# A change to a kernel

A Trainium2 kernel in raw Bass. Each change is traced through the code before it is run; then its result is given, and at the end why.

## The inputs

From the reference program:

~~~python
D_MODEL = 1024
BATCH = 1
SEQ = 256
DEPTH = 2
N_A_LAYERS = DEPTH // 2
N_B_LAYERS = DEPTH - N_A_LAYERS
POOL_WINDOWS = (2, 4, 8, 16)
N_POOL_GROUPS = len(POOL_WINDOWS)
POOL_GROUP = D_MODEL // N_POOL_GROUPS
N_HEADS = 16
QK_NOPE_DIM = 128
QK_ROPE_DIM = 64
QK_DIM = QK_NOPE_DIM + QK_ROPE_DIM
V_DIM = 128
Q_LORA_RANK = 256
KV_LORA_RANK = 128
ROPE_THETA = 10000.0
Q_BLOCK = 128
D_FF = 2816
RMS_EPS = 1e-6
N_EVEN = (DEPTH + 1) // 2
N_ODD = DEPTH // 2
N_NORMS = 6
D_FF_2 = ((8 * D_MODEL // 3 + 127) // 128) * 128
FFN_RES = 0.5
SB_HEADS = 8
SB_HEAD_DIM = 64
SB_WIDTH = SB_HEADS * SB_HEAD_DIM
SB_BLOCK = 128
CONV_CH = D_MODEL // 2
CONV_WIDTH = 31
EVEN_IN = 3 * SB_WIDTH + 2 * CONV_CH
EVEN_OUT = SB_WIDTH + CONV_CH
GLA_HEADS = 4
GLA_KEY = D_MODEL // 2
GLA_VAL = D_MODEL
GLA_DK = GLA_KEY // GLA_HEADS
GLA_DV = GLA_VAL // GLA_HEADS
GATE_RANK = 16
GATE_TAU = 16.0
GLA_CHUNK = 64
ODD_IN = 2 * GLA_KEY + 2 * GLA_VAL + GATE_RANK
NORM_EPS = 1e-6
def setup_inputs(seed=0):
    out = dict(first_inputs(seed))
    for name, value in second_inputs(seed + 1).items():
        if name != "x":
            out[name + "_2"] = value
    return out
def setup_inputs(seed=0):
    import zlib
    import numpy as np
    out = dict(_drawn_inputs(seed))
    spreads = {}
    factors = {'ffn_pre_norm': 2.786,
     'ffn_post_norm': 3.488,
     'kv_in_norm': 7.073,
     'ckv_norm': 7.119,
     'q_lora_norm': 8.0,
     'conv_ln_b_2': 3.471,
     'gla_b_gate_2': 8.0}
    for name, (base, spread) in spreads.items():
        noise = np.random.default_rng([zlib.crc32(name.encode()), seed]).standard_normal(out[name].shape)
        drawn = base * np.exp(spread * noise) if base else spread * noise
        out[name] = __import__('jax').numpy.asarray(drawn.astype(out[name].dtype))
    for name, factor in factors.items():
        out[name] = (out[name] * factor).astype(out[name].dtype)
    return out
~~~

## The kernel

This version passes the check below. Parts that the changes do not touch are left out, as marked.

~~~python
import concourse.bass as bass
from concourse import mybir
from contextlib import ExitStack
P = 128
TOKENS, D, F = 256, 1024, 2816
TT = TOKENS // P
KD = D // P
NF = F // P
HEADS, ROPE, NOPE = 16, 64, 128
GROUP = 4
SB_PAIRS = 4
CONV_W, CONV_TILES = 31, 4
PE_TAPS = (0, 3, 3, 3)
POOL_REACH = 2 * P
# ... lines 15 to 29 left out
NCOL = _at
ROW_USERS = ("pool", "final", "ffn4", "hyb", "ffn5", "ffn6", "gla", "ffn7")
def stage_plan(stages):
    plan, at = [], dict(a=0, b=0, update=0, norm=0, square=0, xt=0, ffn=0, row=0, y=0, scaled=0, deferred=0, turned=0)
    for kind, i in stages:
        name = kind + str(i) if kind == "ffn" else kind
        second = kind in ("hyb", "gla") or (kind == "ffn" and i >= 4)
        reuse = bool(plan) and plan[-1]["kind"] == "kv"
# ... lines 38 to 61 left out
def build(nc, wa, wb, x, cols_in, rows_in, ident_in, trig_in, pool_in, penal_in, sb_in, gla_in, gate_in, taps_in,
# ... lines 63 to 67 left out
    kinds = [s["kind"] for s in plan]
    ctx = ExitStack()
    with ctx:
        def sb(name, shape, dt=f32):
            return ctx.enter_context(nc.sbuf_tensor(name, shape, dt))
        def sem(name):
            return ctx.enter_context(nc.semaphore(name))
        rawA = [sb(f"rawA{i}", [P, 2048]) for i in range(2)]
        rawB = [sb(f"rawB{i}", [P, 1024]) for i in range(2)]
        hiA = [sb(f"hiA{i}", [P, 2048], f32r) for i in range(2)]
        loA = [sb(f"loA{i}", [P, 2048], f32r) for i in range(2)]
# ... lines 79 to 81 left out
        xs = sb("xs", [P, TT, D])
# ... lines 83 to 90 left out
        cols = sb("cols", [P, NCOL])
        ident = sb("ident", [P, P])
# ... lines 93 to 109 left out
        X = ctx.enter_context(nc.psum_tensor("X", [P, 4, 512], f32))
# ... lines 111 to 143 left out
        pool_c = rg.take(4 * (POOL_REACH + P))
        def pool_m(t):
            return (pool_c[:, 0:4 * POOL_REACH], pool_c[:, 4 * POOL_REACH:])[t]
        def pool_s(t):
            return xs[:, t, 0:4 * (POOL_REACH, P)[t]]
        rg = Region()
        kv_sq, kv_r, kv_n = (rg.take(TOKENS) for _ in range(3))
# ... lines 151 to 200 left out
        g_v = rg.take(2, D)
        g_r = rg.take(2, D)
        g_gate = g_sm[:, 0:4, :].rearrange("p a b -> p (a b)")
        g_lr = g_sm[:, 4:6, :].rearrange("p a b -> p (a b)")
        g_abs = g_e.rearrange("p a b -> p (a b)")
        g_exp = g_xq.rearrange("p a b -> p (a b)")
        g_ln = g_xk.rearrange("p a b -> p (a b)")
# ... lines 208 to 216 stand in the diff
        ms_done, eps_done, rstd_done = sem("ms_done"), sem("eps_done"), sem("rstd_done")
        ln_eps = sem("ln_eps")
        sum_eps = sem("sum_eps")
# ... lines 220 to 257 left out
        def tap(c, j):
            w = COL["conv_w"] + CONV_W * c + j
            return s_pad[:, c, j:j + TOKENS], cols[:, w:w + 1]
# ... lines 261 to 273 left out
        def wait_h(engine, s, t, half=1):
            if s["update"] == 0:
                engine.wait_ge(x_loaded[t], 16)
# ... lines 277 to 282 stand in the diff
                if not first:
                    sp.wait_ge(a_lo, n - 1)
                sp.dma_start(rawA[p][:, :], wa[n]).then_inc(a_loaded[p], 16)
            def load_B(n, p, first=False):
# ... lines 287 to 305 stand in the diff
                            load_A(a + p + 2 * j, (a + p) % 2)
                            load_B(b + p + 2 * j, (b + p) % 2)
                elif s["kind"] == "mla":
                    load_A(a, a % 2)
                    for g in range(4):
                        load_A(a + 1 + g, (a + 1 + g) % 2)
                        load_B(b + g, (b + g) % 2)
                    for n in range(a + 5, a + 13):
                        load_A(n, n % 2)
                elif s["kind"] == "gla":
                    for n in range(a, a + 16):
                        load_A(n, n % 2)
                        if n == a:
                            load_B(b, b % 2)
                else:
                    for n in range(a, a + A_TILES[s["kind"]]):
                        load_A(n, n % 2)
            for t in range(TT):
                sp.wait_ge(h_done, 4 * (total["update"] - 1) + 2 * t + 2)
                sp.dma_start(out[t], h[:, t, :]).then_inc(out_done, 16)
            sp.wait_ge(out_done, 32)
        @block.gpsimd
        def _(pool):
            nc.gpsimd.memset(minus_half[:, :], -0.5).then_inc(half_set, 1)
            nc.gpsimd.memset(flag[:, 0:1], 0.0).then_inc(a_free, 2)
            nc.gpsimd.memset(flag[:, 1:2], 0.0).then_inc(b_free, 2)
            pool.wait_ge(half_set, 1)
            def load_row(r):
                user = [s for s in plan if s["name"] == ROW_USERS[r]]
                if not user:
                    return
                if r >= 2:
                    before = [s for s in plan if s["name"] == ROW_USERS[r - 2]][0]
# ... lines 339 to 349 stand in the diff
                    nc.gpsimd.tensor_tensor(rstd[:, n:n + 1], ms_eps[:, n:n + 1], minus_half[:, :],
                                            ALU.pow).then_inc(rstd_done, 1)
                def powers(lo, hi):
# ... lines 353 to 366 left out
                elif not s["reuse"]:
                    sum_power(s["norm"], s["square"] + 2)
                    if s["kind"] == "pool":
# ... lines 370 to 375 stand in the diff
                    if k not in kinds:
                        continue
                    pool.wait_ge(h_done, 4 * s["update"])
                    if k == "mla":
                        pool.dma_start(trig, trig_in).then_inc(phase_loaded[k], 16)
                        pool.dma_start(mask_r[:, :], penal_in).then_inc(phase_loaded[k], 16)
                        nc.gpsimd.tensor_copy(ident_r[:, :], ident[:, :]).then_inc(m_set, 1)
                        nc.gpsimd.memset(k_rope.rearrange("p a b -> p (a b)"), 0.0).then_inc(m_set, 1)
                    if k == "hyb":
                        pool.dma_start(s_const, sb_in).then_inc(phase_loaded[k], 16)
                        pool.dma_start(s_taps, taps_in).then_inc(taps_loaded, 16)
                        nc.gpsimd.memset(s_q.rearrange("p a b c -> p (a b c)"), 0.0).then_inc(s_zeroed, 1)
                        pool.wait_ge(phase_loaded[k], 16)
                        nc.gpsimd.tensor_copy(mask_r[:, :], s_pen).then_inc(s_zeroed, 1)
                    if k == "gla":
                        pool.dma_start(arena[:, 0:20 * P], gla_in).then_inc(phase_loaded[k], 16)
                        pool.dma_start(g_gate, gate_in).then_inc(phase_loaded[k], 16)
                        pool.dma_start(g_ng, rows_in[8:9, 0:GLA_DV].partition_broadcast(P)
                                       ).then_inc(phase_loaded[k], 16)
# ... lines 395 to 415 left out
                if s["name"] in ROW_USERS:
                    r = ROW_USERS.index(s["name"])
# ... lines 418 to 420 left out
        def _(act):
# ... lines 422 to 426 left out
            def split_A(n, p, part=None):
                if isinstance(n, int) and n >= NA:
                    return
                if part != 1 or isinstance(n, int) and n == 0:
                    act.wait_ge(a_loaded[p], loads(n, p))
                    act.wait_ge(a_free, n + 1)
                cut = slice(0, 2 * D) if part is None else slice(D * part, D * part + D)
# ... lines 434 to 439 stand in the diff
                nc.scalar.activation(hiB[p][:, :], rawB[p][:, :], ACT.Copy).then_inc(b_hi, 1)
            def mean_square(n, src, junk, scale, part=0):
                nc.scalar.activation(junk, src, ACT.Square, scale=scale,
                                     accum_out=ms[:, n, part:part + 1]).then_inc(ms_done, 1)
            def norm_in(s):
                if not s["reuse"]:
                    for t in range(TT):
                        for half in range(2):
                            wait_h(act, s, t, half)
                            mean_square(s["norm"] + t, h[:, t, HALF[half]], Y[:, 2 * t + half, :], D ** -0.5, half)
            def xt_hi(s, gain):
                for k in range(KD):
                    if s["reuse"]:
# ... lines 453 to 455 left out
                        act.wait_ge(xt_psum, KD * s["turned"] + (k + 1 if k < 4 else KD))
                    if k >= 6:
# ... lines 458 to 463 stand in the diff
                        wait_y(act, s, t, half)
                        if t:
                            act.wait_ge(ms_done, s["square_post"] + half + 1)
                        junk = (act_s, act_h)[half].rearrange("p a b -> p (a b)")
                        mean_square(s["norm_post"] + t, Y[:, 2 * t + half, :], junk, D ** -0.5, half)
            def ffn(s):
# ... lines 470 to 478 stand in the diff
                    split_A(a + 1, (a + 1) % 2)
# ... lines 480 to 500 stand in the diff
                        act.wait_ge(gate_scaled, NF * s["deferred"] + 1 + f)
                        nc.scalar.activation(act_s[:, p, :], act_s[:, p, :], ACT.Silu).then_inc(silu_done, 1)
# ... lines 503 to 508 stand in the diff
                    nc.scalar.activation(act_hh[:, p, :], act_h[:, p, :], ACT.Copy).then_inc(prod_hi, 1)
                    if not first:
                        split_A(a + 2 + f, (a + p) % 2)
                step(0, 0, first=True)
# ... lines 513 to 523 left out
            def latent(s):
                norm_in(s)
                xt_hi(s, "kv")
                xt_hi(plan[plan.index(s) + 1], "ffn2")
# ... lines 528 to 531 left out
            def latent_root():
                act.wait_ge(kv_root, 1)
                nc.scalar.activation(kv_r, Y[:, 1, 0:TOKENS], ACT.Copy).then_inc(kv_root_out, 1)
            def latent_hi():
                act.wait_ge(ckv_normed, 1)
                nc.scalar.activation(ckvh[:, :], kv_n, ACT.Copy).then_inc(ckv_hi, 1)
            def mla(s):
# ... lines 539 to 542 left out
                def values(g):
                    for t in range(TT):
                        act.wait_ge(mproj_psum, 8 * g + 1 + t)
                        nc.scalar.activation(m_v[:, g % 2, t, :], X[:, t, :], ACT.Copy
# ... lines 547 to 551 left out
                for k in range(2):
                    act.wait_ge(cq_t, k + 1)
                    nc.scalar.activation(cqh[:, k, :], X[:, 2 + k, 0:TOKENS], ACT.Copy,
                                         scale=cols[:, COL["q_lora"] + k:COL["q_lora"] + k + 1]).then_inc(cq_hi, 1)
                def projections(g, head=None):
# ... lines 557 to 559 left out
                    for i in range(GROUP):
# ... lines 561 to 565 left out
                        nc.scalar.activation(m_qk[:, g % 2, i, :], X[:, i % 2, :], ACT.Copy
# ... lines 567 to 579 left out
                def copy_pt(i):
# ... lines 581 to 583 left out
                    nc.scalar.activation(m_pt[:, i % 2, :], p_bank(i)[:, 0:384], ACT.Copy).then_inc(mpt_done, 1)
                def out_hi(i):
                    act.wait_ge(mo_psum, i + 1)
                    nc.scalar.activation(oh(i), o_bank(i), ACT.Copy).then_inc(mo_hi, 1)
# ... lines 588 to 612 left out
            def hyb(s):
# ... lines 614 to 621 left out
                def taps_in_place(c):
                    act.wait_ge(taps_psum, c)
                    nc.scalar.activation(s_acc[:, c, :], pair_bank(c)[:, 0:TOKENS], ACT.Identity,
                                         bias=cols[:, COL["conv_b"] + c:COL["conv_b"] + c + 1]).then_inc(taps_done, 1)
                def pair_in(p):
# ... lines 627 to 631 left out
                    nc.scalar.activation(s_k[:, p, :], bank[:, TOKENS:512], ACT.Copy).then_inc(sqk_done, 1)
# ... lines 633 to 652 left out
                def pair_hi(p):
                    act.wait_ge(so_psum, 2 * p + 2)
                    nc.scalar.activation(xh[:, p, :], Y[:, 2 + p % 2, 0:TOKENS], ACT.Copy).then_inc(cat_hi, 1)
                def value_in(t):
                    act.wait_ge(sv_psum, t + 1)
                    nc.scalar.activation(s_v[:, t, :], Y[:, t, :], ACT.Copy).then_inc(sv_done, 1)
# ... lines 659 to 704 left out
                for c in range(CONV_TILES):
                    act.wait_ge(sxn_done, c + 1)
                    nc.scalar.activation(s_cs[:, c, :], s_xn[:, c, :], ACT.Silu,
                                         scale=cols[:, COL["ln_g"] + c:COL["ln_g"] + c + 1],
                                         bias=cols[:, COL["ln_b"] + c:COL["ln_b"] + c + 1]).then_inc(scs_done, 1)
                    if c % 2:
                        for b_ in (c - 1, c):
                            act.wait_ge(scs_done, b_ + 1)
                            nc.scalar.activation(xh[:, 4 + b_, :], s_cs[:, b_, :], ACT.Copy).then_inc(cat_hi, 1)
# ... lines 714 to 716 left out
            def gla(s):
# ... lines 718 to 720 left out
                def head_in(i):
                    act.wait_ge(gqk_psum, i + 1)
                    nc.scalar.activation(g_qk[:, i, 0:TOKENS], X[:, i, 0:TOKENS], ACT.Copy, scale=float(P) ** -0.5)
                    nc.scalar.activation(g_qk[:, i, TOKENS:512], X[:, i, TOKENS:512], ACT.Copy).then_inc(gqk_done, 1)
                split_B(s["b"], s["b"] % 2)
                act.wait_ge(phase_loaded["gla"], 48)
                nc.scalar.activation(g_levels, g_level, ACT.Copy).then_inc(level_done, 1)
# ... lines 728 to 730 left out
                nc.scalar.activation(g_lr[0:32, :], Y[0:32, 0, 0:TOKENS], ACT.Identity,
                                     bias=cols[0:32, COL["bias_row"]:COL["bias_row"] + 1]).then_inc(glr_done, 1)
                head_in(1)
                split_A(a + 3, (a + 3) % 2)
                for t in range(TT):
                    act.wait_ge(ggate_psum, t + 1)
                    sl = slice(512 * t, 512 * t + 512)
                    nc.scalar.activation(g_abs[:, sl], Y[:, 1 + t, :], ACT.Abs).then_inc(g_chain, 1)
                for t in range(TT):
                    sl = slice(512 * t, 512 * t + 512)
# ... lines 741 to 743 left out
                for t in range(TT):
                    sl = slice(512 * t, 512 * t + 512)
# ... lines 746 to 748 left out
                for t in range(TT):
                    act.wait_ge(ggl_done, t + 1)
                    nc.scalar.activation(g_gl[:, t, :], g_glf[:, t, :], ACT.Copy).then_inc(ggl_hi, 1)
# ... lines 752 to 755 left out
                def cross(i):
                    act.wait_ge(gcross_psum, i + 1)
                    nc.scalar.activation(g_cross[:, i, :], X[:, 0, 0:P], ACT.Copy).then_inc(gcross_done, 1)
                for u in range(8):
# ... lines 760 to 767 left out
                    if u == 1:
                        for t in range(TT):
                            act.wait_ge(gv_psum, t + 1)
                            nc.scalar.activation(g_v[:, t, :], y_tile(t), ACT.Copy).then_inc(gv_done, 1)
# ... lines 772 to 785 left out
                def cat_parts(i):
                    for k in (2 * i, 2 * i + 1):
                        act.wait_ge(gcat_psum, i + 1)
                        nc.scalar.activation(xh[:, k, :], x_pair(k), ACT.Copy).then_inc(cat_hi, 1)
# ... lines 790 to 801 left out
                for n in range(a + 14, a + 17):
                    split_A(n, n % 2)
# ... lines 804 to 810 stand in the diff
                else:
# ... lines 812 to 818 stand in the diff
                if now:
                    dve.wait_ge(vec_chain, chain[0])
            def split_A(n, p):
                if isinstance(n, int) and n >= NA:
                    return
                dve.wait_ge(a_hi, n + 1)
                nc.vector.tensor_tensor(loA[p][:, :], rawA[p][:, :], hiA[p][:, :].bitcast(f32),
                                        ALU.subtract).then_inc(a_lo, 1)
            def split_B(n, p):
                dve.wait_ge(b_hi, n + 1)
                nc.vector.tensor_tensor(loB[p][:, :], rawB[p][:, :], hiB[p][:, :].bitcast(f32),
                                        ALU.subtract).then_inc(b_lo, 1)
# ... lines 831 to 835 left out
            def norm_in(s, dst=None, src=None):
                for t in range(TT):
# ... lines 838 to 841 left out
                    nc.vector.tensor_scalar((dst or diag)(t), src(t) if src else ident[:, :], rstd[:, n:n + 1],
                                            None, ALU.mult).then_inc(diag_done, 1)
            def xt_lo(s, gain):
                for k in range(KD):
                    dve.wait_ge(xh_done, KD * s["xt"] + k + 1)
                    nc.vector.scalar_tensor_tensor(tokens_l(s)[:, k, :], x_slot(k),
# ... lines 848 to 853 stand in the diff
                return row_gain[r % 2]
            def update(s, factor):
                if not s["second"]:
                    for t in range(TT):
                        for half in range(2):
                            cut = HALF[half]
                            wait_y(dve, s, t, half)
                            nc.vector.scalar_tensor_tensor(h[:, t, cut], Y[:, 2 * t + half, :], factor, h[:, t, cut],
# ... lines 862 to 865 left out
                def weighted(t, half):
                    cut = HALF[half]
                    dve.wait_ge(ms_done, s["square_post"] + 2 * t + half + 1)
                    link(nc.vector.scalar_tensor_tensor(xs[:, t, cut], Y[:, 2 * t + half, :], factor, gain[:, cut],
                                                        ALU.mult, ALU.mult), now=False)
                def add(t, half):
                    cut, n = HALF[half], s["norm_post"] + t
                    dve.wait_ge(vec_chain, chain0 + 2 * t + half + 1)
                    dve.wait_ge(rstd_done, n + 1)
                    nc.vector.scalar_tensor_tensor(h[:, t, cut], xs[:, t, cut], rstd[:, n:n + 1], h[:, t, cut],
# ... lines 876 to 881 left out
                weighted(1, 1)
                add(1, 0)
# ... lines 884 to 902 stand in the diff
                    for t in range(TT):
                        add_eps(s["norm"] + t, s["square"] + t + 1, halves=False)
                def step(f, p, first=False, last=False):
                    split_B(b + f, (b + p) % 2)
                    up = X[:, 2 * p + 1, 0:TOKENS]
                    if s["late"]:
                        if first:
# ... lines 910 to 917 left out
                    if first and s["reuse"]:
# ... lines 919 to 924 left out
                    nc.vector.tensor_tensor(act_hl[:, p, :], act_h[:, p, :], act_hh[:, p, :].bitcast(f32),
                                            ALU.subtract).then_inc(prod_lo, 1)
                    if first and s["reuse"]:
# ... lines 928 to 930 left out
                step(0, 0, first=True)
# ... lines 932 to 938 left out
            def pooling(s):
                dve.wait_ge(phase_loaded["pool"], 16)
# ... lines 941 to 944 left out
                for t in range(TT):
                    for half in range(2):
                        cut = HALF[half]
                        wait_y(dve, s, t, half)
                        link(nc.vector.tensor_tensor(xs[:, t, cut], Y[:, 2 * t + half, :], gain[:, cut], ALU.mult))
                        nc.vector.tensor_tensor(h[:, t, cut], xs[:, t, cut], h[:, t, cut], ALU.add).then_inc(h_done, 1)
            def final(s):
                gain = wait_row(s)
                for t in range(TT):
# ... lines 954 to 957 left out
                    for half in range(2):
                        cut = HALF[half]
                        nc.vector.scalar_tensor_tensor(h[:, t, cut], h[:, t, cut], rstd[:, n:n + 1], gain[:, cut],
# ... lines 961 to 967 left out
            def latent(s):
# ... lines 969 to 971 left out
                xt_lo(plan[plan.index(s) + 1], "ffn2")
                split_A(s["a"] + 2, (s["a"] + 2) % 2)
            def latent_keys():
                dve.wait_ge(phase_loaded["mla"], 32)
# ... lines 976 to 993 left out
            def latent_lo():
                dve.wait_ge(ckv_normed, 1)
                dve.wait_ge(ckv_hi, 1)
                nc.vector.tensor_tensor(ckvl[:, :], kv_n, ckvh[:, :].bitcast(f32), ALU.subtract).then_inc(ckv_lo, 1)
            def mla(s):
# ... lines 999 to 1044 left out
                def out_lo(i):
                    dve.wait_ge(mo_hi, i + 1)
                    nc.vector.tensor_tensor(ol(i), o_bank(i), oh(i).bitcast(f32),
                                            ALU.subtract).then_inc(mo_lo, 1)
# ... lines 1049 to 1064 left out
            def hyb(s):
# ... lines 1066 to 1105 left out
                def pair_lo(p):
                    dve.wait_ge(cat_hi, p + 1)
                    nc.vector.tensor_tensor(xl[:, p, :], Y[:, 2 + p % 2, 0:TOKENS], xh[:, p, :].bitcast(f32),
                                            ALU.subtract).then_inc(cat_lo, 1)
# ... lines 1110 to 1163 left out
                for c in range(CONV_TILES):
                    dve.wait_ge(cat_hi, SB_PAIRS + c + 1)
                    nc.vector.tensor_tensor(xl[:, 4 + c, :], s_cs[:, c, :], xh[:, 4 + c, :].bitcast(f32),
                                            ALU.subtract).then_inc(cat_lo, 1)
# ... lines 1168 to 1170 left out
            def gla(s):
# ... lines 1172 to 1177 left out
                dve.wait_ge(phase_loaded["gla"], 48)
                for t in range(TT):
                    dve.wait_ge(gln_done, t + 1)
                    nc.vector.scalar_tensor_tensor(g_glf[:, t, :], Y[:, 1 + t, :], 0.0, g_ln[:, 512 * t:512 * t + 512],
                                                   ALU.min, ALU.subtract).then_inc(ggl_done, 1)
# ... lines 1183 to 1202 left out
                def cat_parts(i):
                    for k in (2 * i, 2 * i + 1):
                        dve.wait_ge(cat_hi, cat0 + 2 * i + 2)
                        nc.vector.tensor_tensor(xl[:, k, :], x_pair(k), xh[:, k, :].bitcast(f32),
                                                ALU.subtract).then_inc(cat_lo, 1)
# ... lines 1208 to 1246 left out
        def _(pe):
# ... lines 1248 to 1254 left out
            def by_weights(out_ap, wh, wl, k, first, last, th=xh, tl=xl):
                mm(out_ap, wh, th[:, k, :], start=first, stop=False)
                mm(out_ap, wh, tl[:, k, :], start=False, stop=False)
                return mm(out_ap, wl, th[:, k, :], start=False, stop=last)
            def by_tokens(out_ap, ah, al, wh, wl, first, last):
                mm(out_ap, ah, wh, start=first, stop=False)
                mm(out_ap, ah, wl, start=False, stop=False)
                return mm(out_ap, al, wh, start=False, stop=last)
            def keep_busy(n):
                for _ in range(n):
                    nc.tensor.transpose(X[:, 3, 384:512], ident[:, :], ident[:, :])
            def transposes(s, t):
# ... lines 1267 to 1270 left out
                for k in range(KD):
# ... lines 1272 to 1274 left out
                    if s["late"]:
                        if k == 0:
                            wait_h(pe, s, t, 0)
                        ins = nc.tensor.transpose(dst, src, ident[:, :])
# ... lines 1279 to 1286 left out
            def wait_A(n):
                pe.wait_ge(a_lo, n + 1)
            def column_block(n, j, width, out_ap):
                wh = bank_view(hiA[n % 2], width, KD, P)
                wl = bank_view(loA[n % 2], width, KD, P)
                for k in range(KD):
                    ins = by_weights(out_ap, wh[:, j, k, :], wl[:, j, k, :], k, k == 0, k == KD - 1)
# ... lines 1294 to 1306 stand in the diff
                                         tokens_h(s), tokens_l(s))
                    if j or done:
                        ins.then_inc(other_done if j else done, 1)
                    if j == 0 and between:
                        between()
                owed.append(a_free)
            def row_tile(n, k0, rows, width, act_of, dst, first, last, marks=False, between=None, last_half=None):
                wh = bank_view(hiA[n % 2], rows, width)
                wl = bank_view(loA[n % 2], rows, width)
                for t in range(TT):
                    for half in range(width // 512):
                        if t and half and last_half:
                            last_half()
                        for r in range(rows):
                            ah, al = act_of(k0 + r)
                            sl = slice(512 * half, 512 * half + 512)
                            ins = by_tokens(dst(t, half), ah[:, P * t:P * t + P], al[:, P * t:P * t + P],
                                            wh[:, r, sl], wl[:, r, sl], first and r == 0, last and r == rows - 1)
                        if marks:
                            ins.then_inc(y_part, 1)
                    if t == 0 and between:
                        between()
                if marks:
                    owed.append(a_free)
                else:
                    ins.then_inc(a_free, 1)
# ... lines 1333 to 1336 left out
            def ffn(s):
                a, b, e = s["a"], s["b"], NF * s["ffn"]
                def latent_variance():
                    ones = cols[:, COL["ones"]:COL["ones"] + 2]
# ... lines 1341 to 1344 left out
                def latent_roots():
                    n = plan[plan.index(s) - 1]["norm_mid"]
                    pe.wait_ge(rstd_done, n + TT)
                    for t in range(TT):
                        ins = mm(Y[:, 1, P * t:P * t + P], rstd[:, n + t:n + t + 1].broadcast_to([P, P]), ident[:, :],
                                 start=True, stop=True)
                    ins.then_inc(kv_root, 1)
                if not s["reuse"]:
                    transposes(s, 0)
                    transposes(s, 1)
                def block_of(f, p, j, between=None):
# ... lines 1356 to 1362 stand in the diff
                    ins.then_inc((gate_psum, up_psum)[j], 1)
                def roots():
                    for t in range(TT):
                        n = s["norm"] + t
                        pe.wait_ge(rstd_done, n + 1)
                        ins = mm(Y[:, 0, P * t:P * t + P], rstd[:, n:n + 1].broadcast_to([P, P]), ident[:, :],
# ... lines 1369 to 1378 stand in the diff
                    pb = (b + p) % 2
                    sl = slice(512 * half, 512 * half + 512)
                    return by_tokens(y_half(t, half), act_hh[:, p, P * t:P * t + P],
                                     act_hl[:, p, P * t:P * t + P], hiB[pb][:, sl], loB[pb][:, sl], first, last)
                def down(f, p, first=False):
                    pe.wait_ge(b_lo, b + 1 + f)
                    pe.wait_ge(prod_lo, e + 1 + f)
                    for t in range(TT):
                        for half in range(2):
                            ins = down_half(p, t, half, first)
                    ins.then_inc(b_free, 1)
                first_block(s, X[:, 0, 0:TOKENS], X[:, 1, 0:TOKENS], gate_psum, up_psum,
                            latent_variance if s["reuse"] else None)
                gate_up(1, 1, fresh=True)
                if s["reuse"]:
                    pe.wait_ge(ckv_lo, 1)
                    pe.wait_ge(k_rope_done, 2)
                down(0, 0, first=True)
# ... lines 1397 to 1417 left out
            def pooling(s):
# ... lines 1419 to 1438 left out
                wh = bank_view(hiA[n % 2], 4, 2, 256)
                wl = bank_view(loA[n % 2], 4, 2, 256)
# ... lines 1441 to 1451 left out
                owed.append(a_free)
# ... lines 1453 to 1471 left out
            def mla(s):
# ... lines 1473 to 1588 left out
                pe.wait_ge(phase_loaded["mla"], 32)
# ... lines 1590 to 1610 left out
            def hyb(s):
# ... lines 1612 to 1615 left out
                pe.wait_ge(phase_loaded["hyb"], 16)
# ... lines 1617 to 1665 left out
                def rest(i):
                    bank = z_bank(i)
                    pe.wait_ge(ssp_done, i + 1)
                    sp = s_sp[:, i % 2, :]
# ... lines 1670 to 1726 left out
                for j in range(4):
                    wait_A(a + 10 + j)
                    pe.wait_ge(cat_lo, 2 * j + 2)
                    row_tile(a + 10 + j, 2 * j, 2, D, x_of, y_half, j == 0, j == 3, marks=j == 3,
                             between=(last_pairs, roots, None, None)[j])
                    if j == 0:
                        variances()
            def gla(s):
# ... lines 1735 to 1739 left out
                pe.wait_ge(phase_loaded["gla"], 48)
# ... lines 1741 to 1758 left out
                def value_tile(n, j, mark):
# ... lines 1760 to 1770 left out
                    owed.append(a_free)
# ... lines 1772 to 1783 left out
                def head_products(c):
                    i, t = GLA_ORDER[c]
                    sl = slice(GLA_DV * i, GLA_DV * (i + 1))
# ... lines 1787 to 1792 left out
                def head_transposes(i):
                    pe.wait_ge(gog_done, 4 if i < 2 else 8)
                    for t in range(TT):
                        for k in (2 * i, 2 * i + 1):
                            ins = nc.tensor.transpose(x_pair(k)[:, P * t:P * t + P], xs[:, t, P * k:P * k + P], ident[:, :])
# ... lines 1798 to 1839 left out
                for j in range(4):
# ... lines 1841 to 1843 left out
                    pe.wait_ge(cat_lo, cat0 + 2 * j + 2)
                    row_tile(a + 12 + j, 2 * j, 2, D, x_of, y_half, j == 0, j == 3, marks=j == 3,
                             last_half=(lambda: pe.wait_ge(gog_done, 8)) if j == 0 else None)
# ... lines 1847 to 1853 stand in the diff
def shape_constants():
    import numpy as np
    i = np.arange(P)
    ident = np.eye(P, dtype=np.float32)
# ... lines 1858 to 1870 left out
    before = (i[:, None] < i[None, :]).astype(np.float32)
# ... lines 1872 to 1887 left out
    return ident, trig, pool, causal, sbc, gla.astype(np.float32)
def lay_out(w):
    import numpy as np
    wa, wb = [], []
# ... lines 1892 to 1903 left out
    for kind, i in STAGES:
        if kind == "ffn":
            g, u, d = ffns[i]
            wa.append(np.stack([column_tiles(g), column_tiles(u)], 2))
            wb.append(d.reshape(NF, P, D))
        if kind == "pool":
            wa.append(w["pool_w"][0].reshape(4, 2, P, 256).transpose(2, 0, 1, 3)[None])
        if kind == "kv":
            m = w["w_dkv"]
            r, r1, r2 = m[:, P:], m[:, P:P + 32], m[:, P + 32:]
            m = np.concatenate([m[:, :P], r, r, r2, r1, r2, r1, np.zeros((D, P), m.dtype)], 1)
            wa.append(m.reshape(2, 4, P, 512).transpose(0, 2, 1, 3))
        if kind == "mla":
            wa.append(blocks(w["w_dq"][0], KD)[None])
            q = w["w_uq"][0].reshape(2, P, HEADS, NOPE + ROPE)
            for g in range(4):
# ... lines 1920 to 1924 left out
                wa.append(np.concatenate([nope] + rot, 1)[None])
# ... lines 1926 to 1928 left out
            wa.append(w["w_o"][0].reshape(8, 2, P, D).transpose(0, 2, 1, 3))
        if kind == "hyb":
            m = w["hyb_w_in_2"][0]
            q, k, v, u, g = (m[:, 512 * n:512 * n + 512] for n in range(5))
            wa.append(np.stack([column_tiles(u), column_tiles(g)], 2))
# ... lines 1934 to 1945 left out
    wa = np.concatenate([t.reshape(len(t), P, 2048) for t in wa])
# ... lines 1947 to 1955 left out
    cols = np.concatenate([col(v) for v in pre] + [np.ones((P, KD), np.float32), col(w["ckv_norm"]),
# ... lines 1957 to 1962 left out
    ident, trig, pool, causal, sbc, gla = shape_constants()
# ... lines 1964 to 1966 left out
    return dict(wa=wa, wb=wb, x=w["x"].reshape(TT, P, D), cols=cols, rows=rows, ident=ident, trig=trig, pool=pool,
                causal=causal, sb=sbc, gla=gla, gate=gate, taps=taps.reshape(P, -1))
# ... lines 1969 to 1981 left out
~~~

## The check

Each version is built for the chip and then run in the instruction-level simulator with its race detector on. The run must end, and the outputs must be finite and agree with the reference within bounds. A version can fail by a data race, a semaphore race, a deadlock, NaN or inf, wrong values, a read of memory that it has not written, or a refusal by the build. The simulator fills memory that was never written with NaN and refuses most reads of bytes that still belong to an earlier tile. The race detector takes semaphore waits and drains, with what follows from them, as order. Queue order serves between TensorE's matmuls and transposes, except in the row-tile case below; on another engine it does not order a compute instruction's write after an earlier compute instruction's read, whatever the distance. It also counts as data races, when nothing orders them, two engines on one PSUM bank and 32-partition quadrant, reads included; two matmuls from different row tiles of one tiling mode into one bank and quadrant; and two Pool instructions in which different Q7 cores both read or both write the same 16 partitions, the cores being counted from each operand's start partition. A wait on an engine's compute instruction covers its earlier compute instructions. Most reads of SBUF or PSUM bytes last written under another tensor's name are refused, padding included.

## Change 1, to the kernel above

~~~diff
--- before.py
+++ after.py
@@ -208,9 +208,10 @@
         a_loaded = [sem(f"a_loaded{i}") for i in range(2)]
         b_loaded = [sem(f"b_loaded{i}") for i in range(2)]
         a_hi, a_lo, a_free = sem("a_hi"), sem("a_lo"), sem("a_free")
-        head_loaded, head_hi, head_lo = sem("head_loaded"), sem("head_hi"), sem("head_lo")
+        head_loaded, head_hi, head_lo = [sem("head_loaded0"), sem("head_loaded1")], sem("head_hi"), sem("head_lo")
         b_hi, b_lo, b_free = sem("b_hi"), sem("b_lo"), sem("b_free")
         x_loaded, const_loaded = [sem("x_loaded0"), sem("x_loaded1")], sem("const_loaded")
+        ident_loaded, zero_set = sem("ident_loaded"), sem("zero_set")
         phase_loaded = {k: sem(f"{k}_loaded") for k in ("pool", "mla", "hyb", "gla")}
         row_loaded = [sem("row_loaded0"), sem("row_loaded1")]
         half_set = sem("half_set")
@@ -277,6 +278,7 @@
             else:
                 engine.wait_ge(h_done, 4 * (s["update"] - 1) + 2 * t + half + 1)
         HALF = [slice(0, 512), slice(512, 1024)]
+        HEAD_AFTER = (0, 3, 5, 7)
         @block.sync
         def _(sp):
             def load_A(n, p, first=False):
@@ -287,19 +289,20 @@
                 if not first:
                     sp.wait_ge(b_lo, n - 1)
                 sp.dma_start(rawB[p][:, :], wb[n]).then_inc(b_loaded[p], 16)
-            sp.dma_start(ident[:, :], ident_in).then_inc(const_loaded, 16)
-            sp.dma_start(cols[:, :], cols_in).then_inc(const_loaded, 16)
+            sp.dma_start(ident[:, :], ident_in).then_inc(ident_loaded, 16)
             for t in range(TT):
                 sp.dma_start(h[:, t, :], x[t]).then_inc(x_loaded[t], 16)
-            sp.dma_start(rawA[0][:, 0:D], wa[0][:, 0:D]).then_inc(head_loaded, 16)
+            sp.dma_start(rawA[0][:, 0:512], wa[0][:, 0:512]).then_inc(head_loaded[0], 16)
+            sp.dma_start(cols[:, :], cols_in).then_inc(const_loaded, 16)
+            sp.dma_start(rawA[0][:, 512:D], wa[0][:, 512:D]).then_inc(head_loaded[1], 16)
             sp.dma_start(rawA[0][:, D:2 * D], wa[0][:, D:2 * D]).then_inc(a_loaded[0], 16)
             for s in plan:
                 a, b = s["a"], s["b"]
                 if s["kind"] == "ffn":
                     peel = 2 if a == 0 else 0
                     for f in range(peel):
-                        if f:
-                            load_A(a + f, (a + f) % 2, first=True)
+                        if f == 0:
+                            load_A(a + 1, (a + 1) % 2, first=True)
                         load_B(b + f, (b + f) % 2, first=True)
                     with sp.Fori(peel // 2, NF // 2) as j:
                         for p in range(2):
@@ -339,11 +342,6 @@
                     pool.wait_ge(h_done, 4 * before["update"] + 4)
                 pool.dma_start(row_gain[r % 2][:, :], rows_in[r:r + 1, :].partition_broadcast(P)
                                ).then_inc(row_loaded[r % 2], 16)
-            pool.wait_ge(a_hi, 1)
-            load_row(0)
-            if "pool" in kinds:
-                pool.dma_start(pool_c, pool_in).then_inc(phase_loaded["pool"], 16)
-            load_row(1)
             pending, eps_taken, sums_taken = [], [0], [0]
             for s in plan:
                 def power(n):
@@ -370,6 +368,12 @@
                         sum_power(s["norm"] + 1, s["square"] + 4)
                     else:
                         powers(s["norm"] + 1, s["norm"] + 2)
+                if s["a"] == 0:
+                    load_row(0)
+                    pool.wait_ge(a_hi, 4)
+                    if "pool" in kinds:
+                        pool.dma_start(pool_c, pool_in).then_inc(phase_loaded["pool"], 16)
+                    load_row(1)
                 while pending:
                     load_row(pending.pop())
                 for k in before_mixer:
@@ -434,6 +438,17 @@
                 ins = nc.scalar.activation(hiA[p][:, cut], rawA[p][:, cut], ACT.Copy)
                 if part != 0:
                     ins.then_inc(a_hi, 1)
+                return ins
+            def head_quarter(q):
+                if q < 2:
+                    act.wait_ge(head_loaded[q], 16)
+                else:
+                    act.wait_ge(a_loaded[0], 16)
+                if q == 0:
+                    act.wait_ge(a_free, 1)
+                cut = slice(512 * q, 512 * q + 512)
+                nc.scalar.activation(hiA[0][:, cut], rawA[0][:, cut], ACT.Copy
+                                     ).then_inc(a_hi if q == 3 else head_hi, 1)
             def split_B(n, p):
                 act.wait_ge(b_loaded[p], loads(n, p))
                 act.wait_ge(b_free, n + 1)
@@ -458,6 +473,8 @@
                         act.wait_ge(xl_done, KD * s["xt"] + k - 1)
                     nc.scalar.activation(tokens_h(s)[:, k, :], x_slot(k), ACT.Copy,
                                          scale=cols[:, COL[gain] + k:COL[gain] + k + 1]).then_inc(xh_done, 1)
+                    if s["a"] == 0 and k in HEAD_AFTER:
+                        head_quarter(HEAD_AFTER.index(k))
             def norm_out(s):
                 for t in range(TT):
                     for half in range(2):
@@ -470,9 +487,7 @@
                 a, b, e = s["a"], s["b"], NF * s["ffn"]
                 warm(ACT.Silu)
                 if a == 0:
-                    act.wait_ge(head_loaded, 16)
-                    act.wait_ge(a_free, 1)
-                    nc.scalar.activation(hiA[0][:, 0:D], rawA[0][:, 0:D], ACT.Copy).then_inc(head_hi, 1)
+                    act.wait_ge(const_loaded, 16)
                 if s["reuse"]:
                     latent_square()
                 if a and not s["ahead"]:
@@ -480,21 +495,22 @@
                 if not s["reuse"]:
                     xt_hi(s, s["name"])
                 if a == 0:
-                    split_A(0, 0, 1)
-                    split_A(1, 1)
+                    split_A(1, 1, 0).then_inc(head_hi, 1)
+                    split_A(1, 1, 1)
                 if s["late"]:
                     for t in range(TT):
                         mean_square(s["norm"] + t, h[:, t, :], xs[:, t, :], D ** -0.5)
                 split_B(b, b % 2)
                 def step(f, p, first=False, last=False):
                     if first:
-                        split_A(a + 2, a % 2, 0)
+                        if a:
+                            split_A(a + 2, a % 2, 0)
                         if s["late"]:
                             act.wait_ge(root_psum, s["deferred"] + 1)
                             nc.scalar.activation(root, Y[:, 0, 0:TOKENS], ACT.Copy).then_inc(root_done, 1)
                         if s["reuse"]:
                             latent_root()
-                        split_A(a + 2, a % 2, 1)
+                        split_A(a + 2, a % 2, 1 if a else 0)
                     else:
                         split_B(b + f, (b + p) % 2)
                     if s["late"]:
@@ -503,6 +519,8 @@
                     else:
                         act.wait_ge(gate_psum, e + 1 + f)
                         nc.scalar.activation(act_s[:, p, :], X[:, 2 * p, 0:TOKENS], ACT.Silu).then_inc(silu_done, 1)
+                    if first and a == 0:
+                        split_A(a + 2, a % 2, 1)
                     if first and s["reuse"]:
                         latent_hi()
                     act.wait_ge(prod_done, e + 1 + f)
@@ -804,7 +822,6 @@
                 norm_out(s)
             act.wait_ge(half_set, 1)
             warm(ACT.Copy)
-            act.wait_ge(const_loaded, 32)
             for s in plan:
                 if s["kind"] == "final":
                     norm_in(s)
@@ -812,7 +829,16 @@
                     {"ffn": ffn, "pool": pooling, "kv": latent, "mla": mla, "hyb": hyb, "gla": gla}[s["kind"]](s)
         @block.vector
         def _(dve):
+            nc.vector.memset(xs[:, 0, 0:P], 0.0).then_inc(zero_set, 1)
             chain = [0]
+            def head_quarter(q):
+                if q == 3:
+                    dve.wait_ge(a_hi, 1)
+                else:
+                    dve.wait_ge(head_hi, q + 1)
+                cut = slice(512 * q, 512 * q + 512)
+                nc.vector.tensor_tensor(loA[0][:, cut], rawA[0][:, cut], hiA[0][:, cut].bitcast(f32), ALU.subtract
+                                        ).then_inc(a_lo if q == 3 else head_lo, 1)
             def link(ins, now=True):
                 chain[0] += 1
                 ins.then_inc(vec_chain, 1)
@@ -848,6 +874,8 @@
                                                    cols[:, COL[gain] + k:COL[gain] + k + 1],
                                                    tokens_h(s)[:, k, :].bitcast(f32), ALU.mult, ALU.subtract
                                                    ).then_inc(xl_done, 1)
+                    if s["a"] == 0 and k in HEAD_AFTER:
+                        head_quarter(HEAD_AFTER.index(k))
             def wait_row(s):
                 r = ROW_USERS.index(s["name"])
                 dve.wait_ge(row_loaded[r % 2], 16 * (r // 2 + 1))
@@ -884,19 +912,19 @@
                 add(1, 1)
             def ffn(s):
                 a, b, e = s["a"], s["b"], NF * s["ffn"]
-                if a == 0:
-                    dve.wait_ge(head_hi, 1)
-                    nc.vector.tensor_tensor(loA[0][:, 0:D], rawA[0][:, 0:D], hiA[0][:, 0:D].bitcast(f32), ALU.subtract
-                                            ).then_inc(head_lo, 1)
                 if s["reuse"]:
                     latent_keys()
                 else:
                     xt_lo(s, s["name"])
                 if a == 0:
-                    dve.wait_ge(a_hi, 1)
-                    nc.vector.tensor_tensor(loA[0][:, D:2 * D], rawA[0][:, D:2 * D],
-                                            hiA[0][:, D:2 * D].bitcast(f32), ALU.subtract).then_inc(a_lo, 1)
-                split_A(a + 1, (a + 1) % 2)
+                    dve.wait_ge(head_hi, 4)
+                    nc.vector.tensor_tensor(loA[1][:, 0:D], rawA[1][:, 0:D], hiA[1][:, 0:D].bitcast(f32), ALU.subtract
+                                            ).then_inc(head_lo, 1)
+                    dve.wait_ge(a_hi, 2)
+                    nc.vector.tensor_tensor(loA[1][:, D:2 * D], rawA[1][:, D:2 * D],
+                                            hiA[1][:, D:2 * D].bitcast(f32), ALU.subtract).then_inc(a_lo, 1)
+                else:
+                    split_A(a + 1, (a + 1) % 2)
                 if s["reuse"]:
                     latent_eps(plan[plan.index(s) - 1])
                 if s["late"]:
@@ -1294,13 +1322,16 @@
                 return ins
             def first_block(s, out_ap, other_ap, done, other_done, between=None):
                 n = s["a"]
-                if n == 0:
-                    pe.wait_ge(head_lo, 1)
                 for j, dst in enumerate((out_ap, other_ap)):
-                    if n or j:
+                    if n:
                         wait_A(n)
                     wh, wl = bank_view(hiA[n % 2], 2, KD, P), bank_view(loA[n % 2], 2, KD, P)
                     for k in range(KD):
+                        if n == 0 and k % 4 == 0:
+                            if j and k:
+                                wait_A(0)
+                            else:
+                                pe.wait_ge(head_lo, 2 * j + k // 4 + 1)
                         if j == 0:
                             wait_x(s, k)
                         ins = by_weights(dst, wh[:, j, k, :], wl[:, j, k, :], k, k == 0, k == KD - 1,
@@ -1356,7 +1387,7 @@
                     pa = (a + p) % 2
                     wh, wl = bank_view(hiA[pa], 2, KD, P), bank_view(loA[pa], 2, KD, P)
                     for k in range(KD):
-                        if k == (2 if s["reuse"] else 5) and between:
+                        if k == (2 if s["reuse"] else 5 if a else 6) and between:
                             between()
                         ins = by_weights(X[:, 2 * p + j, 0:TOKENS], wh[:, j, k, :], wl[:, j, k, :], k,
                                          k == 0, k == KD - 1, tokens_h(s), tokens_l(s))
@@ -1369,10 +1400,15 @@
                                  start=True, stop=True)
                     ins.then_inc(root_psum, 1)
                 def gate_up(f, p, fresh=False):
-                    pe.wait_ge(a_lo, a + f + 1)
+                    if fresh and a == 0:
+                        pe.wait_ge(head_lo, 4)
+                    else:
+                        pe.wait_ge(a_lo, a + f + 1)
                     if not fresh:
                         pe.wait_ge(prod_done, e - 1 + f)
                     block_of(f, p, 0, (roots if s["late"] else latent_roots) if fresh else None)
+                    if fresh and a == 0:
+                        pe.wait_ge(a_lo, 2)
                     block_of(f, p, 1)
                     owed.append(a_free)
                 def down_half(p, t, half, first=False, last=False):
@@ -1847,7 +1883,10 @@
                     if j == 0:
                         head_transposes(2)
                         head_transposes(3)
-            pe.wait_ge(const_loaded, 32)
+            pe.wait_ge(zero_set, 1)
+            for _ in range(24):
+                nc.tensor.matmul(X[:, 3, 384:512], xs[:, 0, 0:P], xs[:, 0, 0:P], start=True, stop=True)
+            pe.wait_ge(ident_loaded, 16)
             for s in plan:
                 if s["kind"] != "final":
                     {"ffn": ffn, "pool": pooling, "kv": latent, "mla": mla, "hyb": hyb, "gla": gla}[s["kind"]](s)
~~~

### Trace

1. Hunks, in order.
- Semaphores: `head_loaded` becomes a pair, and `ident_loaded` and `zero_set` are new.
- `HEAD_AFTER = (0, 3, 5, 7)` is new.
- SP: ident gets its own semaphore, so `const_loaded` now counts only cols. rawA[0] arrives as 0:512, 512:1024 and 1024:2048. `load_A(1)` now precedes `load_B(0)`.
- Pool: the row and pool_c loads move inside the stage loop, with `a_hi >= 4` before pool_c.
- ACT: `split_A` returns its instruction, `head_quarter` is called inside `xt_hi`, and tile 1 is split in two halves. The halves of tile 2 move around the root copy and Silu.
- ACT: the start wait `const_loaded, 32` goes, and 16 is awaited in ffn.
- DVE: memset of xs[:, 0, 0:128], head quarters inside `xt_lo`, and tile 1 in two halves.
- PE: finer waits in `first_block` and `gate_up`, roots at k 6, 24 warm-up matmuls into X bank 3, and a wait on `ident_loaded`.

2. Does every reader of ident and cols still have an order after its DMA? PE waits `ident_loaded, 16` before its first transpose. In the first ffn, `gate_up(1, 1, fresh=True)` passes `roots if s["late"] else latent_roots`. That stage has no kv stage before it, so it must be late, and its transposes use `ident` on PE. No DVE diag read therefore belongs to that stage. ACT waits `xt_psum` and DVE waits `xh_done`, so both come after PE's ident wait before any later diag. Pool's `tensor_copy(ident_r...)` follows `h_done`. For cols, ACT waits `const_loaded, 16` before `xt_hi`, and DVE's first cols read follows `xh_done`. Only one DMA now increments `const_loaded`, and both printed waits for 32 are removed. No printed line still asks for 32.

3. Rotation of the head quarters. `rawA[0]` is read at 512q.
- ACT q0 waits `head_loaded[0], 16` and q1 waits `head_loaded[1], 16`.
- q2 and q3 wait `a_loaded[0], 16`, which covers 1024:2048.

Could tile 2's DMA meet that 16? `load_A(2)` waits `a_lo >= 1`, which DVE gives only after q3, so tile 0 is the only source. The counts are head_hi 1, 2, 3, then a_hi 1. DVE waits head_hi 1, 2, 3, then a_hi 1, and gives head_lo 1, 2, 3, then a_lo 1. The a_lo wait covers earlier DVE reads of rawA[0], and DVE's a_hi wait covers ACT's reads. Overwriting rawA[0] is ordered.

4. Can ACT and DVE block each other in this interleave? ACT at k 6 waits xl_done 5, which DVE gives at k 4. ACT at k 7 waits 6, given at DVE k 5 before its q2. DVE's q0 after k 0 needs ACT's q0 after its k 0, and that needs only DMA 0 and a_free 1, set by Pool's memset. DVE q1 needs ACT q1 after k 3, with no xl wait yet. DVE q2 needs ACT q2 after k 5, and q3 needs ACT k 7, for which xl 6 already stands. There is no cycle.

5. `first_block`: the view is (2, 8, 128), so element (j, k) lies at 1024j + 128k, in quarter 2j + k//4. The waits are:
- j 0, k 0: head_lo 1.
- j 0, k 4: head_lo 2.
- j 1, k 0: head_lo 3.
- j 1, k 4: `wait_A(0)`, which is a_lo 1.

All match. Previously the a_lo wait before j 1 also stood after the whole of `xt_lo`. Does bank 1 now get written while slots are still being read? The j 0 loop calls `wait_x(s, k)` up to k 7 before j 1 begins, so PE's issue point is still behind the token operands. For bank 0, the old head_lo 1 came before `xt_lo`, so that protection never came from it.

6. Tile 1. `split_A(1, 1, 0)` waits a_loaded[1] and a_free 2. Part 0 carries no increment of its own, so `.then_inc(head_hi, 1)` gives 4, and the return is not None because 1 is below NA. Part 1 gives a_hi 2. DVE waits head_hi 4 and gives head_lo 4, then waits a_hi 2 and gives a_lo 2. PE `gate_up(1, 1, fresh=True)` waits head_lo 4 for j 0, which uses 0:1024, then a_lo 2 for j 1. `load_A(3)` waits a_lo 2, after both DVE reads of rawA[1]. The operand halves and waits agree.

7. Order around the root copy. PE issues roots at k 6 of block 1's j 0 and waits rstd_done. ACT has done both halves of tile 1 and the late mean squares before `step`. DVE's half splits need only ACT work from before those squares, and `add_eps` follows. Pool's power comes before its new block in program order; lines 353 to 366 are left out, but the printed tail of that branch stands ahead of the inserted lines. So root_psum arrives.

ACT then runs `split_A(2, 0, 0)`, needing a_free 3 and the second load. The old code met that a_free before the root copy, and nothing in the new a_free path waits for tile 2. Then gate_scaled, Silu, and part 1 gives a_hi 3. Does DVE ask for a_hi 3 before giving gate_scaled? The place of its tile 2 split is among left-out lines 910 to 930, so this cannot be shown. The printed lines show no such wait there, and ACT's later tiles are split at a step's end.

Part 1 has no a_free wait of its own, but part 0's wait stands earlier on the same queue and covers the whole of hiA[0].

8. Pool. `s["a"] == 0` holds only for the opening ffn, since later stages start past its 22 tiles. `load_row(0)` writes a row_gain never used before. a_hi 4 is tile 3, split at the end of peeled step 1. Does that need Pool? The a_free and b_free seeds and the powers are issued already, and the first ffn's update is not `second`, so no row is needed. Tile 3's a_free 4 comes from PE block 1. The wait ends, and pool_c is loaded later than before, so its arena bytes gain no new early overlap.

9. Warm-up matmuls. DVE writes xs[:, 0, 0:128] in fp32, and `pe.wait_ge(zero_set, 1)` precedes the reads. Both operands are SBUF [128,128] and the output is 128 columns in one bank, `start=True`, which is legal. The next writer of xs is ACT's junk `xs[:, t, :]`, after `xt_psum` waits; those cover PE's earlier matmuls, and through zero_set the memset too. Bank 3 has no other engine at that time, and later PE writes stay in queue order. The Trainium skill says a start clears bits, not data, and no group is open yet. All zeros give a finite result.

10. SP order. `load_A(1, first=True)` has no wait and reaches rawA[1] once. The Fori then begins at j 1 with tiles 2 and 3, so each of tiles 0 to 21 is loaded once. Roots at k 6 write Y bank 0, not the open group's bank 2.

11. Weighing: no fault followed. The riskiest new access is PE reading loA[0] and loA[1] by parts, closed by `pe.wait_ge(head_lo, 2 * j + k // 4 + 1)` and `pe.wait_ge(a_lo, 2)`. The zeroed xs is closed by `zero_set` and `xt_psum`. The residual doubt is a deadlock if unseen DVE lines take tile 2 before the gate scaling. The forecast is a pass.

Verdict before the run: it passes the check (chance of passing: 83 in 100).

### Result

The version passed the check. It also gave the right result on a Trainium2 chip.

## Why change 1 passed

A near version deadlocked:

~~~text
DeadlockException: Deadlock detected!
simulate(): machine quiescent with 41 timeline(s) still parked — deadlock:
  core 0 I-10649: parked on SemWait { wait: SyncWait { sync_type: semaphore, id: 112, ant_name: Some("b_lo"), wait_mode: sem_ge_reg, wait_value: None, wait_reg: Some("SP_tmp_67") }, receive_overhead_ns: 0 }
  core 0 I-2491: parked on SemWait { wait: SyncWait { sync_type: semaphore, id: 138, ant_name: Some("root_done"), wait_mode: sem_ge_imm, wait_value: Some(1), wait_reg: None }, receive_overhead_ns: 11 }
[cut]
~~~

From that version to this one:

~~~diff
--- before.py
+++ after.py
@@ -343,9 +343,4 @@
                 pool.dma_start(row_gain[r % 2][:, :], rows_in[r:r + 1, :].partition_broadcast(P)
                                ).then_inc(row_loaded[r % 2], 16)
-            pool.wait_ge(a_hi, 4)
-            load_row(0)
-            if "pool" in kinds:
-                pool.dma_start(pool_c, pool_in).then_inc(phase_loaded["pool"], 16)
-            load_row(1)
             pending, eps_taken, sums_taken = [], [0], [0]
             for s in plan:
@@ -374,4 +369,10 @@
                     else:
                         powers(s["norm"] + 1, s["norm"] + 2)
+                if s["a"] == 0:
+                    load_row(0)
+                    pool.wait_ge(a_hi, 4)
+                    if "pool" in kinds:
+                        pool.dma_start(pool_c, pool_in).then_inc(phase_loaded["pool"], 16)
+                    load_row(1)
                 while pending:
                     load_row(pending.pop())
~~~

The easiest break is Pool's wait for `a_hi` 4. That count needs tile 3, which ACT splits at the end of the peeled step 1. ACT reaches it only after `act.wait_ge(root_psum, s["deferred"] + 1)` in the first step. PE issues the root matmuls after `pe.wait_ge(rstd_done, n + 1)`, and Pool's `power` supplies `rstd_done`.

This version places `pool.wait_ge(a_hi, 4)` in the stage loop, after the branch that issues the first ffn's powers. The chain from rstd through `root_psum`, the root copy and tiles 2 and 3 can therefore finish.

The near version put the same wait ahead of `for s in plan:`. Pool then needed tile 3 before it would issue any power, and tile 3 needed the powers. Its message shows one timeline parked on `root_done` 1 and another on a `b_lo` register wait. The first is ACT's root copy never made; the second is likely SP starved of later splits. Pool's own parked wait falls in the cut part, so the full cycle comes from the code.

The deciding rule is in the code: Pool runs its stream in order, so a wait must not precede work that its own count depends on.

The trace in hindsight. Step 8 decided the case: it asked whether `a_hi` 4 needs Pool and answered that "the powers are issued already". The recount agrees: tiles 0 to 3 give `a_hi` 4, and tile 3's `a_free` 4 is the seed of 2 plus tiles 0 and 1. Step 7 supplied the link from `rstd_done` to the root copy. Step 7's doubt about DVE taking tile 2 before the gate scaling rested on left-out lines; the pass settles that it does not deadlock in the simulator, and the chip run also gave the right result. Step 2's claim that the first ffn is late, and step 7's reading of the powers' place, on which step 8 rests, also leaned on partly unprinted lines.

To carry over. When a wait on a later tile's count is added to or moved on an engine's stream, follow that count back to its producers. Check that none of them needs work the same engine issues after the wait.
